# A change to a kernel

A Trainium2 kernel in raw Bass. Each change is traced through the code before it is run; then its result is given, and at the end why.

## The inputs

From the reference program:

~~~python
D_MODEL = 1024
BATCH = 1
SEQ = 1024
DEPTH = 1
CHUNK = 64
HEAD_DIM = 64
NORM_EPS = 1e-6
SB_HEADS = 4
SB_BLOCK = 128
SWA_HEADS = 4
SWA_KV_HEADS = 2
SWA_GROUP = SWA_HEADS // SWA_KV_HEADS
SWA_WINDOW = 128
SWA_WINDOW_CHUNKS = SWA_WINDOW // CHUNK
GLA_HEADS = 4
GLA_DK = 64
GLA_DV = 128
GLA_GATE_RANK = 16
GLA_GATE_TAU = 16.0
SB_W = SB_HEADS * HEAD_DIM
SWA_QW = SWA_HEADS * HEAD_DIM
SWA_KVW = SWA_KV_HEADS * HEAD_DIM
GLA_KW = GLA_HEADS * GLA_DK
GLA_VW = GLA_HEADS * GLA_DV
MIX_W = SB_W + SWA_QW + GLA_VW
IN_SPLITS = (SB_W, SB_W, SB_W, SWA_QW, SWA_KVW, SWA_KVW, GLA_KW, GLA_KW, GLA_VW, GLA_VW, GLA_GATE_RANK)
IN_W = sum(IN_SPLITS)
PEER_HEADS = 8
PEER_KEYS = 128
PEER_EXPERTS = PEER_KEYS * PEER_KEYS
PEER_DQ = 256
PEER_TOPK = 16
PEER_TOKEN_BLOCK = 128
kernel_name = "hybrid_sb_swa_gla_peer_trunk"
F32 = jnp.float32
_drawn_inputs = setup_inputs
def setup_inputs(seed: int = 0) -> dict:
    key = jax.random.key(seed)
    ks = jax.random.split(key, 20)
    n = jax.random.normal
    L, D = DEPTH, D_MODEL
    return {
        "x": n(ks[0], (BATCH, SEQ, D), F32),
        "c": n(ks[1], (BATCH, D), F32),
        "w_ada": n(ks[2], (L, D, 6 * D), F32) * (0.3 * D ** -0.5),
        "b_ada": n(ks[3], (L, 6 * D), F32) * 0.01,
        "g_norm_mix": 1.0 + 0.02 * n(ks[4], (L, D), F32),
        "w_in": n(ks[5], (L, D, IN_W), F32) * D ** -0.5,
        "g_q": 1.0 + 0.02 * n(ks[6], (L, HEAD_DIM), F32),
        "g_k": 1.0 + 0.02 * n(ks[7], (L, HEAD_DIM), F32),
        "sinks": 0.5 * n(ks[8], (L, SWA_HEADS), F32),
        "w_gla_a": n(ks[9], (L, GLA_GATE_RANK, GLA_KW), F32) * GLA_GATE_RANK ** -0.5,
        "b_gla_a": 0.01 * n(ks[10], (L, GLA_KW), F32),
        "g_mix_out": 1.0 + 0.02 * n(ks[11], (L, MIX_W), F32),
        "w_out": n(ks[12], (L, MIX_W, D), F32) * MIX_W ** -0.5,
        "g_norm_ffn": 1.0 + 0.02 * n(ks[13], (L, D), F32),
        "w_peer_q": n(ks[14], (L, D, PEER_HEADS * PEER_DQ), F32) * D ** -0.5,
        "peer_keys": n(ks[15], (L, 2, PEER_KEYS, PEER_DQ // 2), F32) * (PEER_DQ // 2) ** -0.5,
        "peer_u": n(ks[16], (L, PEER_EXPERTS, D), F32) * D ** -0.5,
        "peer_v": n(ks[17], (L, PEER_EXPERTS, D), F32),
    }
def setup_inputs(seed=0):
    import zlib
    import numpy as np
    out = dict(_drawn_inputs(seed))
    spreads = {}
    factors = {'b_ada': 3.414,
     'g_norm_mix': 6.988,
     'g_q': 8.0,
     'g_k': 8.0,
     'sinks': 8.0,
     'w_gla_a': 3.623,
     'b_gla_a': 64.0,
     'g_mix_out': 21.594,
     'g_norm_ffn': 26.198}
    for name, (base, spread) in spreads.items():
        noise = np.random.default_rng([zlib.crc32(name.encode()), seed]).standard_normal(out[name].shape)
        drawn = base * np.exp(spread * noise) if base else spread * noise
        out[name] = __import__('jax').numpy.asarray(drawn.astype(out[name].dtype))
    for name, factor in factors.items():
        out[name] = (out[name] * factor).astype(out[name].dtype)
    return out
~~~

## The kernel

This version passes the check below. Parts that the changes do not touch are left out, as marked.

~~~python
from contextlib import ExitStack
import numpy as np
import concourse.bass as bass
from concourse import mybir
F32 = mybir.dt.float32
F32R = mybir.dt.float32r
BF16 = mybir.dt.bfloat16
U32 = mybir.dt.uint32
ALU = mybir.AluOpType
ACT = mybir.ActivationFunctionType
AX = mybir.AxisListType
LINE = 512
P = 128
T = 1024
NT = T // P
D = 1024
KD = D // P
HALF = 512
EPS = 1e-6
HD = 64
H = 4
DV = 128
CHUNK = 64
NC = T // CHUNK
RANK = 16
TAU = 16.0
PH = 8
KEYS = 128
TOPK = 16
NEG = -1.0e30
SOFT_LINEAR = 30.0
NFM = 8
TMW = 256
NTM = 7
TM_SBV, TM_SWQ, TM_SWK, TM_SWV, TM_GV, TM_GG = 0, 256, 512, 640, 768, 1280
QKG = 6
SWA_ORDER = (0, 2, 1, 3)
NA = 4
NB_TILES = NT - NA
TA = NA * P
TBD = NB_TILES * P
PICKS = P * NA
class Steps:
    def __init__(self, eng, sem):
        self.eng, self.sem, self.n = eng, sem, 0
    def link(self, ins):
        self.n += 1
        ins.then_inc(self.sem, 1)
# ... lines 49 to 57 stand in the diff
        name=nc.get_next_instruction_name(), engine=mybir.EngineType.Activation, ins=[], outs=[],
        act_func_set_id=EXP_AND_LN))
def allocators(nc, ctx):
    def sb(name, shape, dt=F32):
        return ctx.enter_context(nc.sbuf_tensor(name, shape, dt, align_bytes=LINE if dt is F32R else 32))
    def ps(name, shape, dt=F32):
        return ctx.enter_context(nc.psum_tensor(name, shape, dt))
    def sem(name):
        TAKEN.append(nc.alloc_semaphore(name))
        return TAKEN[-1]
    return sb, ps, sem
class Norm:
    def __init__(self, nc, ctx, k, src, which, hi, lo, tag):
        sb, ps, sem = allocators(nc, ctx)
        self.nc, self.k, self.src, self.which, self.hi, self.lo = nc, k, src, which, hi, lo
        self.x = sb(tag + "x", [P, 4, D])
        self.square = sb(tag + "square", [P, D])
        self.ssq = sb(tag + "ssq", [P, NT])
        self.std = sb(tag + "std", [P, NT])
        self.rstd = sb(tag + "rstd", [P, NT])
        self.eps = sb(tag + "eps", [P, 1])
        self.xn = sb(tag + "xn", [P, 2, D])
        self.full = sb(tag + "full", [P, 2, KD, P])
        self.turned = ps(tag + "turned", [P, 2, KD, P])
        self.x_in = [sem(tag + f"x_in{b}") for b in range(4)]
        (self.ssq_ready, self.std_ready, self.rstd_ready, self.normed, self.turned_ready, self.full_ready,
         self.hi_ready, self.lo_ready, self.eps_ready) = map(
            sem, [tag + n for n in ("ssq_ready", "std_ready", "rstd_ready", "normed", "turned_ready", "full_ready",
                                    "hi_ready", "lo_ready", "eps_ready")])
    def columns(self, parts, n):
        per = NT // len(parts)
        return parts[n // per][:, :, n % per * P:(n % per + 1) * P]
    def load(self, sp, n):
        if n >= 4:
            sp.wait_ge(self.normed, n - 3)
        sp.dma_start(self.x[:, n % 4], self.src[n * P:(n + 1) * P, :]).then_inc(self.x_in[n % 4], 16)
    def deviation(self, act, n):
        act.wait_ge(self.x_in[n % 4], 16 * (n // 4 + 1))
        if n == 0:
            act.wait_ge(self.eps_ready, 1)
        self.nc.scalar.activation(self.square[:], self.x[:, n % 4], ACT.Square,
                                  accum_out=self.ssq[:, n:n + 1]).then_inc(self.ssq_ready, 1)
        act.wait_ge(self.ssq_ready, n + 1)
        self.nc.scalar.activation(self.std[:, n:n + 1], self.ssq[:, n:n + 1], ACT.Sqrt, bias=self.eps[:, 0:1],
                                  scale=1.0 / D).then_inc(self.std_ready, 1)
    def split_high(self, act, n):
        act.wait_ge(self.full_ready, n + 1)
        self.nc.scalar.activation(self.columns(self.hi, n), self.full[:, n % 2], ACT.Copy).then_inc(self.hi_ready, 1)
    def prepare(self, dve):
        self.nc.vector.memset(self.eps[:], EPS).then_inc(self.eps_ready, 1)
    def normalise(self, dve, n):
        dve.wait_ge(self.std_ready, n + 1)
        dve.wait_ge(self.x_in[n % 4], 16 * (n // 4 + 1))
# ... lines 111 to 125 left out
    def split_low(self, pool, n):
        pool.wait_ge(self.hi_ready, n + 1)
        self.nc.gpsimd.tensor_tensor(self.columns(self.lo, n), self.full[:, n % 2],
                                     self.columns(self.hi, n).bitcast(F32), ALU.subtract).then_inc(self.lo_ready, 1)
# ... lines 130 to 151 left out
    def on_gpsimd(self, pool):
        for n in range(NT):
            self.split_low(pool, n)
# ... lines 155 to 253 left out
def project_in(nc, k, d, hi, lo, fm, tm, wide_row):
    with ExitStack() as ctx:
# ... lines 256 to 325 left out
        with nc.Block(no_gpsimd_drain=True) as block:
# ... lines 327 to 382 left out
            def _(dve):
# ... lines 384 to 398 left out
                def take(i):
# ... lines 400 to 403 left out
                    if m in (2, 5):
                        gate = (k.gate1, k.gate2)[which][:, at]
                        nc.vector.tensor_tensor(gate, gate, row, ALU.subtract).then_inc(row_taken, 1)
                    elif m == 3:
                        nc.vector.tensor_tensor(k.shift[:, which, js], k.b_col[:, m, js], row[:, 0:HJ],
                                                ALU.subtract).then_inc(row_taken, 1)
                    else:
                        s.link(nc.vector.tensor_tensor(column[:], k.b_col[:, m, js], row[:, 0:HJ], ALU.subtract))
# ... lines 412 to 435 left out
                for n, (kind, j, wide) in enumerate(jobs):
# ... lines 437 to 440 left out
                    nc.vector.tensor_tensor(wlo[:, 0:KD * wide], raw[:, n % 2, 0:KD * wide],
                                            whi[:, n % 2, 0:KD * wide].bitcast(F32), ALU.subtract).then_inc(lo_ready, 1)
# ... lines 443 to 458 left out
            def _(pe):
# ... lines 460 to 481 left out
                for n, (kind, j, wide) in enumerate(jobs):
# ... lines 483 to 489 left out
                    if kind == "pair":
                        wh = whi[:, n % 2].rearrange("p (j k c) -> p k j c", j=2, c=TMW)
                        wl = wlo[:].rearrange("p (j k c) -> p k j c", j=2, c=TMW)
                        low_half, last_half = KD // 2 * (j % 2), j % 2 == 1
                        for i, t in enumerate(turns):
# ... lines 495 to 502 left out
                            for kk in range(KD // 2):
                                for a in (hi, lo):
                                    nc.tensor.matmul(bank(t), a[:, low_half + kk, at], wh[:, kk],
                                                     start=not last_half and kk == 0 and a is hi, stop=False)
                        pe.wait_ge(lo_ready, n + 1)
                        for i, t in enumerate(turns):
                            at = slice(t * P, (t + 1) * P)
                            for kk in range(KD // 2):
                                mm = nc.tensor.matmul(bank(t), hi[:, low_half + kk, at], wl[:, kk], start=False,
# ... lines 512 to 762 left out
def sliding_window(nc, k, d, tm, o):
    W2 = 2 * P
    with ExitStack() as ctx:
# ... lines 766 to 770 left out
        top = sb("sw_top", [P, 2, H])
# ... lines 772 to 792 left out
        with nc.Block(no_gpsimd_drain=True) as block:
# ... lines 794 to 828 left out
            def _(dve):
# ... lines 830 to 842 left out
                for m in range(NT):
# ... lines 844 to 849 left out
                    nc.vector.tensor_reduce(top[:, b], logit[:, b, :, cols(m)], AX.X, ALU.max).then_inc(raw_taken, 1)
# ... lines 851 to 853 left out
                    s.link(nc.vector.scalar_tensor_tensor(below[:, b], top[:, b], -1.0, less_sinks[:], ALU.mult, ALU.min))
# ... lines 855 to 1061 left out
class Clear:
    PIECES = 8
    def __init__(self, nc, ctx, scratch):
# ... lines 1065 to 1067 left out
        self.zero_ready, self.cleared = sem("clear_zero_ready"), sem("clear_cleared")
    def zero(self, pool):
        self.nc.gpsimd.memset(self.zeros[:], 0.0).then_inc(self.zero_ready, 1)
    def part(self, sp, which):
        each = KEYS // (2 * self.PIECES)
        sp.wait_ge(self.zero_ready, 1)
        for piece in range(which * self.PIECES, (which + 1) * self.PIECES):
            dst = self.scratch[piece * each:(piece + 1) * each].rearrange("a i t -> i a t")
            sp.dma_start(dst, self.zeros[:].unsqueeze(1).to_broadcast([P, each, TBD])).then_inc(self.cleared, 16)
    def done(self, sp):
        sp.wait_ge(self.cleared, 16 * 2 * self.PIECES)
class OutWeights:
    def __init__(self, d, first, arrived):
        self.d, self.first, self.arrived = d, first, arrived
# ... lines 1082 to 1084 left out
def project_out_and_norm(nc, k, d, o, w_out, x1, his, los, load_ahead):
    with ExitStack() as ctx:
        sb, ps, sem = allocators(nc, ctx)
        SLOTS = 3
        PIECES = 4
        KQ = KD // PIECES
        hi = sb("po_hi", [P, 2, KD, P], F32R)
        lo = sb("po_lo", [P, 2, KD, P], F32R)
        second, second_low = split_in_place(nc, ctx, "po_w_second", [P, KD, HALF])
        raw, wlo = (w_out.first[0], second), (w_out.first[1], second_low)
        whi = sb("po_whi", [P, 2, KD, HALF], F32R)
        x = sb("po_x", [P, SLOTS, D])
        ssq, std, rstd = (sb("po_" + n, [P, NT]) for n in ("ssq", "std", "rstd"))
        eps = sb("po_eps", [P, 1])
        turned = ps("po_turned", [P, 2, KD, P])
        y = ps("po_y", [P, 2, HALF])
        turned2 = ps("po_turned2", [P, KD, P])
        x_in = [sem(f"po_x_in{b}") for b in range(SLOTS)]
        turned_ready, hi_ready, lo_ready, whi_ready, wlo_ready, y_ready, gated_ready, x1_ready, stored, \
            ssq_ready, std_ready, rstd_ready, normed, turned2_ready, full_ready, hi2_ready, lo2_ready, eps_ready \
            = map(sem, ("po_turned_ready", "po_hi_ready", "po_lo_ready", "po_whi_ready", "po_wlo_ready", "po_y_ready",
                        "po_gated_ready", "po_x1_ready", "po_stored", "n2_ssq_ready", "n2_std_ready", "n2_rstd_ready",
                        "n2_normed", "n2_turned_ready", "n2_full_ready", "n2_hi_ready", "n2_lo_ready", "n2_eps_ready"))
        units = [(s, 2 * p + b) for p in range(NT // 2) for s in range(2) for b in range(2)]
        ends = [units.index((1, t)) for t in range(NT)]
        def rows(a, t):
            return a[t * P:(t + 1) * P, :]
        def columns(parts, t):
            return parts[t // NA][:, :, t % NA * P:(t % NA + 1) * P]
        def slot(t):
            return x[:, t % SLOTS]
        def blocks(t):
            return x[:, t % SLOTS].rearrange("p (k c) -> p k c", k=KD)
        with nc.Block(no_gpsimd_drain=True) as block:
            @block.sync
            def _(sp):
                w_out.load(sp, 1, raw[1])
                for t in range(NT):
                    if t >= SLOTS:
                        sp.wait_ge(lo2_ready, t - SLOTS + 1)
                    sp.dma_start(slot(t), rows(d["x"], t)).then_inc(x_in[t % SLOTS], 16)
                load_ahead(sp)
            @block.gpsimd
            def _(pool):
                def store(t):
                    pool.wait_ge(x1_ready, ends[t] + 1)
                    pool.dma_start(rows(x1, t), o[:, t]).then_inc(stored, 16)
                def split_low(t):
                    pool.wait_ge(hi2_ready, t + 1)
                    nc.gpsimd.tensor_tensor(columns(los, t), blocks(t), columns(his, t).bitcast(F32),
                                            ALU.subtract).then_inc(lo2_ready, 1)
                for p in range(0, NT, 2):
# ... lines 1137 to 1143 stand in the diff
                def split_w(s, q):
                    if q == 0:
                        act.wait_ge(w_out.arrived[s], 16)
                    at = slice(q * KQ, (q + 1) * KQ)
                    nc.scalar.activation(whi[:, s, at], raw[s][:, at], ACT.Copy).then_inc(whi_ready, 1)
                def split_high(t):
                    act.wait_ge(turned_ready, t + 1)
                    if t >= 2:
                        act.wait_ge(y_ready, ends[t - 2] + 1)
                    nc.scalar.activation(hi[:, t % 2], turned[:, t % 2], ACT.Copy).then_inc(hi_ready, 1)
                def deviation(t):
                    act.wait_ge(x1_ready, ends[t] + 1)
                    nc.scalar.activation(slot(t), o[:, t], ACT.Square, accum_out=ssq[:, t:t + 1]).then_inc(ssq_ready, 1)
                    act.wait_ge(ssq_ready, t + 1)
                    nc.scalar.activation(std[:, t:t + 1], ssq[:, t:t + 1], ACT.Sqrt, bias=eps[:, 0:1],
                                         scale=1.0 / D).then_inc(std_ready, 1)
                def modulated_high(t):
                    act.wait_ge(full_ready, t + 1)
                    nc.scalar.activation(columns(his, t), blocks(t), ACT.Copy).then_inc(hi2_ready, 1)
                split_w(0, 0)
                split_high(0)
                for q in range(1, PIECES):
                    split_w(0, q)
                split_high(1)
                for q in range(PIECES):
                    split_w(1, q)
                act.wait_ge(eps_ready, 1)
                for p in range(0, NT, 2):
                    if p:
                        modulated_high(p - 2)
                        modulated_high(p - 1)
                    for t in (p, p + 1):
                        if t + 2 < NT:
                            split_high(t + 2)
                        deviation(t)
                modulated_high(NT - 2)
                modulated_high(NT - 1)
            @block.vector
            def _(dve):
                def split_w(s, q):
                    dve.wait_ge(whi_ready, PIECES * s + q + 1)
                    at = slice(q * KQ, (q + 1) * KQ)
                    nc.vector.tensor_tensor(wlo[s][:, at], raw[s][:, at], whi[:, s, at].bitcast(F32),
                                            ALU.subtract).then_inc(wlo_ready, 1)
                def split_low(t):
                    dve.wait_ge(hi_ready, t + 1)
                    if t >= 2:
                        dve.wait_ge(y_ready, ends[t - 2] + 1)
                    nc.vector.tensor_tensor(lo[:, t % 2], turned[:, t % 2], hi[:, t % 2].bitcast(F32),
                                            ALU.subtract).then_inc(lo_ready, 1)
                def residual(n):
                    s, t = units[n]
                    at = slice(s * HALF, (s + 1) * HALF)
                    dve.wait_ge(y_ready, n + 1)
                    nc.vector.tensor_tensor(o[:, t, at], y[:, n % 2], k.gate1[:, at], ALU.mult).then_inc(gated_ready, 1)
                    dve.wait_ge(gated_ready, n + 1)
                    dve.wait_ge(x_in[t % SLOTS], 16 * (t // SLOTS + 1))
                    nc.vector.tensor_tensor(o[:, t, at], o[:, t, at], x[:, t % SLOTS, at], ALU.add).then_inc(x1_ready, 1)
                def normalise(t):
                    dve.wait_ge(std_ready, t + 1)
                    nc.vector.reciprocal(rstd[:, t:t + 1], std[:, t:t + 1]).then_inc(rstd_ready, 1)
                    dve.wait_ge(rstd_ready, t + 1)
                    nc.vector.tensor_scalar(slot(t), o[:, t], rstd[:, t:t + 1], None, ALU.mult).then_inc(normed, 1)
                def modulate(t):
                    dve.wait_ge(turned2_ready, t + 1)
                    for j in range(KD):
                        last = nc.vector.tensor_scalar(blocks(t)[:, j], turned2[:, j], k.scale[:, 1, j:j + 1],
                                                       k.shift[:, 1, j:j + 1], ALU.mult, ALU.add)
                    last.then_inc(full_ready, 1)
                nc.vector.memset(eps[:], EPS).then_inc(eps_ready, 1)
                split_w(0, 0)
                split_low(0)
                for q in range(1, PIECES):
                    split_w(0, q)
                split_low(1)
                for q in range(PIECES):
                    split_w(1, q)
                for p in range(0, NT, 2):
                    for b in range(2):
                        residual(2 * p + b)
                        if p:
                            modulate(p - 2 + b)
                    for b in range(2):
                        residual(2 * p + 2 + b)
                        if p + b + 2 < NT:
                            split_low(p + b + 2)
# ... lines 1230 to 1235 stand in the diff
                    if t >= 2:
                        pe.wait_ge(lo_ready, t - 1)
                    for j in range(KD):
                        mm = nc.tensor.transpose(turned[:, t % 2, j], o[:, t, j * P:(j + 1) * P], k.ident[:])
                    mm.then_inc(turned_ready, 1)
                def turn_normed(t):
                    pe.wait_ge(normed, t + 1)
                    if t:
                        pe.wait_ge(full_ready, t)
                    for j in range(KD):
                        mm = nc.tensor.transpose(turned2[:, j], slot(t)[:, j * P:(j + 1) * P], k.ident[:])
                    mm.then_inc(turned2_ready, 1)
                turn(0)
                turn(1)
                for n, (s, t) in enumerate(units):
                    if s == 0:
                        pe.wait_ge(lo_ready, t + 1)
                    if n >= 2:
                        pe.wait_ge(gated_ready, n - 1)
                    for kk in range(KD):
                        if t == 0 and kk % KQ == 0:
                            pe.wait_ge(wlo_ready, PIECES * s + kk // KQ + 1)
                        for a, b in ((hi, whi[:, s]), (hi, wlo[s]), (lo, whi[:, s])):
                            mm = nc.tensor.matmul(y[:, n % 2], a[:, t % 2, kk], b[:, kk],
                                                  start=kk == 0 and a is hi and b is not wlo[s],
                                                  stop=kk == KD - 1 and a is lo)
                    mm.then_inc(y_ready, 1)
                    if s == 0:
                        if t + 2 < NT:
                            turn(t + 2)
                        if t >= 2:
                            turn_normed(t - 2)
                turn_normed(NT - 2)
                turn_normed(NT - 1)
PER_HEAD = 12
LEAD = 4
class Ahead:
    def __init__(self, nc, ctx, d, hi, lo, acts, tag, inputs):
        sb, ps, sem = allocators(nc, ctx)
        self.nc, self.src, self.hi, self.lo, self.acts = nc, d["peer_u"], hi, lo, acts
        self.u, self.uhi, self.ulo = inputs.u, inputs.uhi, inputs.ulo
        self.out = sb(tag + "act", [P, 2, TA])
        self.ps = ps(tag + "dots", [P, 2, TA])
        self.u_in = [sem(tag + "u_in0"), sem(tag + "u_in1")]
        self.stored = [sem(tag + "stored0"), sem(tag + "stored1")]
        self.uhi_ready, self.ulo_ready, self.dots_ready, self.gelu_ready = (
            sem(tag + n) for n in ("uhi_ready", "ulo_ready", "dots_ready", "gelu_ready"))
    def load(self, sp, n, c):
        src = self.src[n] if isinstance(n, int) else self.src[bass.ds(n, 1)].rearrange("a p k i -> (a p) k i")
        sp.dma_start(self.u[:, c], src).then_inc(self.u_in[c], 16)
    def load_first(self, sp):
        self.load(sp, 0, 0)
        self.load(sp, 1, 1)
# ... lines 1289 to 1303 left out
    def split_low(self, dve, n, c, first):
        dve.wait_ge(self.uhi_ready, n + 1)
        if not first:
            dve.wait_ge(self.dots_ready, n - 1)
        for kk in (slice(0, KD // 2), slice(KD // 2, KD)):
            last = self.nc.vector.scalar_tensor_tensor(self.ulo[:, c, kk], self.uhi[:, c, kk].bitcast(F32), -1.0,
                                                       self.u[:, c, kk], ALU.mult, ALU.add)
        last.then_inc(self.ulo_ready, 1)
# ... lines 1312 to 1372 left out
def route(nc, k, d, hi, lo, sparse, acts, scratch, inputs, stream):
# ... lines 1374 to 1379 left out
    with ExitStack() as ctx:
# ... lines 1381 to 1386 left out
        before = sb("ro_before", [P, NB_TILES, TOPK])
# ... lines 1388 to 1392 left out
        score = sb("ro_score", [P, 2, NT, KEYS])
        rest = sb("ro_rest", [P, NT, KEYS])
        top = sb("ro_top", [P, 2, NT, TOPK])
        top_at = sb("ro_top_at", [P, 2, NT, TOPK], U32)
# ... lines 1397 to 1420 left out
        with nc.Block(no_gpsimd_drain=True) as block:
# ... lines 1422 to 1444 left out
            def _(pool):
                elements = scratch[:].rearrange("a i t -> (a i t)").unsqueeze(1)
                places = dense_place[:].rearrange("p q t -> p (q t)")
                def split(h, p):
                    pool.wait_ge(hi_ready, 2 * h + p + 1)
                    nc.gpsimd.tensor_tensor(wlo[:, p], raw[:, p], whi[:, p].bitcast(F32),
                                            ALU.subtract).then_inc(lo_ready, 1)
# ... lines 1452 to 1520 left out
            def _(act):
# ... lines 1522 to 1524 left out
                def head(h, first, last):
# ... lines 1526 to 1530 left out
                    def scores(p):
# ... lines 1532 to 1534 left out
                        nc.scalar.activation(score[:, p], s_ps[:], ACT.Copy).then_inc(score_ready, 1)
# ... lines 1536 to 1573 left out
            def _(dve):
                def gates(h, link, low_half):
                    dve.wait_ge(exp_ready, h + 1)
                    link(nc.vector.tensor_reduce(total[:], shifted[:], AX.X, ALU.add))
                    link(nc.vector.reciprocal(inverse[:], total[:]))
                    at, earlier = slice(h * TOPK, (h + 1) * TOPK), slice(0, h * TOPK)
                    nc.vector.scalar_tensor_tensor(dense_expert[:, :, at], second_key[:, NA:, at], float(KEYS),
                                                   first_key[:, NA:, at], ALU.mult, ALU.add)
                    link(nc.vector.tensor_tensor(gate[:, :, at], shifted[:],
                                                 inverse[:].unsqueeze(2).to_broadcast([P, NT, TOPK]), ALU.mult))
                    for t in range(NB_TILES):
                        nc.vector.tensor_scalar(dense_place[:, at, t], dense_expert[:, t, at], float(TBD),
                                                sparse.token[:, t:t + 1], ALU.mult, ALU.add)
                    if h == 0:
                        nc.vector.tensor_copy(dense_gate[:, :, at], gate[:, NA:, at]).then_inc(dense_ready, 1)
                        return
                    for t in range(NB_TILES):
                        shape = [P, TOPK, h * TOPK]
                        same = equal[:, 0:TOPK * h * TOPK].rearrange("p (a b) -> p a b", a=TOPK)
                        link(nc.vector.tensor_tensor(same, dense_expert[:, t, at].unsqueeze(2).to_broadcast(shape),
                                                     dense_expert[:, t, earlier].unsqueeze(1).to_broadcast(shape),
                                                     ALU.is_equal))
                        low_half()
                        link(nc.vector.tensor_tensor(same, same, gate[:, NA + t, earlier].unsqueeze(1).to_broadcast(shape),
                                                     ALU.mult))
                        link(nc.vector.tensor_reduce(before[:, t], same, AX.X, ALU.add))
                    nc.vector.tensor_tensor(dense_gate[:, :, at], gate[:, NA:, at], before[:], ALU.add).then_inc(dense_ready, 1)
                def head(h, first, final=False):
                    low = [2 if first else LEAD]
                    def low_half(count=1):
                        for _ in range(count):
                            n = low[0]
                            ahead.split_low(dve, PER_HEAD * h + n, n % 2, False)
                            low[0] += 1
                    def top16(values, at, source, left, lows, ending=0):
                        for i in range(2):
                            src = left if i else source
                            part = slice(8 * i, 8 * i + 8)
                            for t in range(NT):
                                last = nc.vector.max(values[:, t, part], src[:, t])
                            low_half(lows)
                            link(last)
                            for t in range(NT):
                                last = nc.vector.max_index(at[:, t, part], values[:, t, part], src[:, t])
                            if i == 0:
                                for t in range(NT):
                                    last = nc.vector.match_replace(left[:, t], values[:, t, part], src[:, t], LOWEST)
                            low_half(lows or ending)
                            link(last)
                    if not first:
                        gates(h - 1, link, low_half)
                        if h == 1:
                            low_half(4)
# ... lines 1627 to 1633 stand in the diff
                                                       top[:, 0, :, a:z].unsqueeze(3).to_broadcast([P, NT, z - a, wide]),
                                                       top[:, 1, :, 0:wide].unsqueeze(2).to_broadcast([P, NT, z - a, wide]),
                                                       ALU.add)
                    link(last)
                    top16(best, best_at, cand, cand_rest, 1 if first else 0, 0 if first else 1)
                    nc.vector.tensor_scalar(half_at[:, 0], best_at[:], 4, None, ALU.logical_shift_right)
                    nc.vector.tensor_scalar(half_at[:, 1], best_at[:], 2, None, ALU.logical_shift_right)
                    link(nc.vector.tensor_scalar(mask[:], best_at[:], float(WIDE), float(TOPK - SHORT), ALU.is_lt, ALU.mult))
                    nc.vector.tensor_scalar(mask[:], mask[:], SHORT - 1, None, ALU.bitwise_or)
                    nc.vector.tensor_copy(half[:, 0], half_at[:, 0])
                    link(nc.vector.tensor_scalar(short_row[:], half_at[:, 1], float(ROWS - WIDE // SHORT), None, ALU.add))
                    nc.vector.tensor_tensor(shifted[:], best[:], best[:, :, 0:1].to_broadcast([P, NT, TOPK]),
                                            ALU.subtract).then_inc(shifted_ready, 1)
                    nc.vector.tensor_tensor(half[:, 0], half[:, 0], short_row[:], ALU.max)
# ... lines 1648 to 1654 stand in the diff
                        link(nc.vector.tensor_tensor(pick[:], pick[:],
                                                     top_key[:, p].unsqueeze(2).to_broadcast([P, NT, TOPK, TOPK]),
                                                     ALU.mult))
                        link(nc.vector.tensor_reduce(dst[:, :, bass.ds(h * TOPK, TOPK)], pick[:], AX.X, ALU.add))
                    assert low[0] == PER_HEAD + LEAD + (4 if final else 0), low
                for c in range(2):
                    ahead.split_low(dve, c, c, True)
                links = [0]
                def link(ins):
                    links[0] += 1
                    ins.then_inc(vec, 1)
                    dve.wait_ge(vec, links[0])
                    dve.nop(nofuse=True)
                dve.wait_ge(const_in, 32)
                dve.wait_ge(token_ready, 1)
                for h in range(PH):
                    head(h, h == 0, h == PH - 1)
                low = [PH * PER_HEAD + LEAD + 4]
                def low_half():
                    ahead.split_low(dve, low[0], low[0] % 2, False)
                    low[0] += 1
                low_half()
                gates(PH - 1, link, low_half)
                while low[0] < KEYS - 2:
                    low_half()
                nc.vector.scalar_tensor_tensor(expert[:], second_key[:, 0:NA], float(KEYS), first_key[:, 0:NA],
                                               ALU.mult, ALU.add).then_inc(expert_ready, 1)
                dve.wait_ge(expert_ready, 1)
                nc.vector.tensor_copy(sparse.row[:].rearrange("p q t -> p t q"), expert[:])
                for t in range(NA):
                    nc.vector.tensor_scalar(sparse.place[:, :, t], expert[:, t], float(TA), sparse.token[:, t:t + 1],
                                            ALU.mult, ALU.add)
                nc.vector.tensor_copy(sparse.gate[:].rearrange("p q t -> p t q"), gate[:, 0:NA])
                for n in range(KEYS - 2, KEYS):
                    ahead.split_low(dve, n, n % 2, False)
                dve.wait_ge(ahead.dots_ready, KEYS - 1)
                stream.low_u(dve, 0, 0)
RING = 8
def experts(nc, k, d, hi, lo, total, scratch, acts, sparse, x1, result, stream):
    CH = KEYS
    ST = CH // 2
    NY = 2 * NB_TILES
    HELD = NY // 4
    ADDED = NY - HELD
    PER = PICKS // ST
    assert PER == RING
    with ExitStack() as ctx:
        sb, ps, sem = allocators(nc, ctx)
        u, uhi, ulo, v = stream.u, stream.uhi, stream.ulo, stream.v
        vhi = sb("ex_vhi", [P, 2, 2, D], F32R)
        vlo = sb("ex_vlo", [P, 2, 2, D], F32R)
        g = sb("ex_g", [P, 2, TBD])
# ... lines 1707 to 1728 left out
        which = sparse.row[:].rearrange("p q t -> p (q t)")
# ... lines 1730 to 1961 left out
                        last = nc.vector.tensor_tensor(total[:, t], total[:, t], k.gate2[:], ALU.mult)
                    last.then_inc(gated, 1)
                    dve.wait_ge(gated, t + 1)
                    dve.wait_ge(x1_in[t], 16)
                    nc.vector.tensor_tensor(total[:, t], total[:, t], ring[:, t], ALU.add).then_inc(result_ready, 1)
                weigh_picks(ST - 1, 1, ST // 2 - 1)
                for j in range(2 * PER):
                    add_row(ST - 1, j, False)
                    if j % 2 and j // 2 < ADDED:
                        add(ST - 1, j // 2, False)
                dve.wait_ge(row_added, 2 * PICKS)
                for t in range(NT):
                    if t == NA:
                        dve.wait_ge(held_ready, HELD * ST)
                        dve.wait_ge(y_added, ADDED * ST)
                    finish(t)
class Kept:
    pass
class Sparse:
    def __init__(self, nc, ctx):
        def sb(name, shape, dt=F32):
            return ctx.enter_context(nc.sbuf_tensor(name, shape, dt, side="right"))
        self.token = sb("sp_token", [P, NA])
        self.row = sb("sp_row", [P, P, NA], U32)
        self.place = sb("sp_place", [P, P, NA], U32)
        self.gate = sb("sp_gate", [P, P, NA])
def trunk(nc, d, out):
    TAKEN.clear()
    x1 = nc.dram_tensor("x1_scratch", [T, D], F32)
    gates = nc.dram_tensor("gate_scratch", [KEYS, P, TBD], F32)
    acts = nc.dram_tensor("act_scratch", [KEYS, P, TA], F32)
    with ExitStack() as ctx:
        sb, ps, sem = allocators(nc, ctx)
        k = Kept()
        k.ident = sb("ident", [P, P])
        k.shift, k.scale = sb("shift", [P, 2, KD]), sb("scale", [P, 2, KD])
        k.gate2 = sb("gate2", [P, D])
        with ExitStack() as mix:
            def sbm(name, shape, dt=F32):
                return mix.enter_context(nc.sbuf_tensor(name, shape, dt, side="right"))
            k.gate1 = sbm("gate1", [P, D])
            k.c_act, k.b_col, k.g_col = sbm("c_act", [P, KD]), sbm("b_col", [P, 6, KD]), sbm("g_col", [P, 2, KD])
            k.late_column = sbm("late_column", [P, KD // 2])
            names = ("ident", "neg_tri", "neg_ones", "sb_far", "sb_near")
            with ExitStack() as parts:
                sbp = allocators(nc, parts)[0]
                k.neg_tri, k.neg_ones, k.sb_far, k.sb_near = (sbp(n, [P, P]) for n in names[1:])
                constants = tuple(zip((k.ident, k.neg_tri, k.neg_ones, k.sb_far, k.sb_near), names))
                with ExitStack() as normed:
                    hi, lo = (normed.enter_context(nc.sbuf_tensor(n, [P, KD, T], F32R, side="right", align_bytes=LINE))
                              for n in ("h_hi", "h_lo"))
                    adaln_and_norm(nc, k, d, constants, hi, lo)
                    fm = sbp("fm", [P, NFM, T])
# ... lines 2015 to 2020 stand in the diff
                k.mix_gain = sbp("mix_gain", [P, D])
                w_out = OutWeights(d, split_in_place(nc, mix, "w_out_first", [P, KD, HALF], "right"), [sem(f"w_out_arrived{s}") for s in range(2)])
                sliding_window(nc, k, d, tm, o)
                stick_breaking(nc, k, d, fm, tm, o, w_out, clear)
            hi_b, lo_b = sb("h2_hi_b", [P, KD, TBD], F32R), sb("h2_lo_b", [P, KD, TBD], F32R)
            picks = ctx.enter_context(ExitStack())
            sbp = allocators(nc, picks)[0]
            hi_a, lo_a = sbp("h2_hi_a", [P, KD, TA], F32R), sbp("h2_lo_a", [P, KD, TA], F32R)
# ... lines 2029 to 2035 stand in the diff
        routing.close()
        picks.close()
        total = sb("total", [P, NT, D])
        experts(nc, k, d, hi_b, lo_b, total, gates, acts, sparse, x1, out, stream)
def _layout(inputs):
    def rep(a, shape):
        return np.ascontiguousarray(np.broadcast_to(a, shape))
    def col(a):
        return np.ascontiguousarray(np.asarray(a).reshape(-1, P).T)
    x = {n: np.asarray(a) for n, a in inputs.items()}
    order = np.array(SWA_ORDER)
    w_in = x["w_in"][0]
    cuts = np.cumsum([0, 256, 256, 256, 256, 128, 128, 256, 256, 512, 512, RANK])
    sb_q, sb_k, sb_v, sw_q, sw_k, sw_v, gl_q, gl_k, gl_v, gl_g, gl_r = (
        w_in[:, a:b] for a, b in zip(cuts[:-1], cuts[1:]))
    sw_q = sw_q.reshape(D, H, HD)[:, order].reshape(D, H * HD)
    def blocks(w, wide):
        return np.ascontiguousarray(w.reshape(KD, P, -1, wide).transpose(2, 1, 0, 3).reshape(-1, P, KD * wide))
    b_ada = x["b_ada"][0].reshape(6, D)
    s_idx, t_idx = np.arange(P)[:, None], np.arange(P)[None, :]
    t_pos, key_pos = np.arange(P)[:, None], np.arange(2 * P)[None, :] - P
    chunk_gap = t_pos // CHUNK - np.floor_divide(key_pos, CHUNK)
    slopes = 2.0 ** (-8.0 * np.arange(1, H + 1) / H)
    dist = np.abs(t_pos - key_pos)
    bias = np.where(((chunk_gap == 0) | (chunk_gap == 1))[:, None, :], -slopes[None, :, None] * dist[:, None, :], NEG)
    f = np.float32
    return {
        "x": x["x"][0], "w_ada": x["w_ada"][0], "w_out": x["w_out"][0],
        "c_col": col(x["c"][0]),
        "b_ada_col": np.ascontiguousarray(b_ada.reshape(6, KD, P).transpose(2, 0, 1)),
        "b_gate_rep": rep(b_ada[[2, 5]][None], (P, 2, D)),
        "g_norm_col": np.ascontiguousarray(np.stack([col(x["g_norm_mix"][0]), col(x["g_norm_ffn"][0])], 1)),
        "w_in_fm": blocks(np.concatenate([sb_q, sb_k, gl_q, gl_k], 1), P),
        "w_in_lr": blocks(gl_r, RANK)[0],
        "w_in_tm": blocks(np.concatenate([sb_v, sw_q, sw_k, sw_v, gl_v, gl_g], 1), TMW),
        "qk_gain_rep": rep(np.stack([x["g_q"][0]] * 4 + [x["g_k"][0]] * 2)[None], (P, 6, HD)),
        "swa_bias": bias.astype(f),
        "sinks_rep": rep(x["sinks"][0][None], (P, H)),
        "w_gla_a": x["w_gla_a"][0], "b_gla_col": col(x["b_gla_a"][0]),
        "chunk_fresh": rep((np.arange(T) % CHUNK != 0).astype(f)[None], (P, T)),
        "gla_near": ((s_idx <= t_idx) & (s_idx // CHUNK == t_idx // CHUNK)).astype(np.uint32),
        "g_mix_rep": rep(x["g_mix_out"][0][None], (P, D)),
        "w_peer_q": np.ascontiguousarray(x["w_peer_q"][0].reshape(KD, P, PH, 2, P).transpose(2, 1, 3, 0, 4)),
        "peer_keys_T": np.ascontiguousarray(x["peer_keys"][0].transpose(2, 0, 1)),
        "iota_rep": rep(np.arange(P, dtype=f)[None], (P, P)),
        "peer_u": np.ascontiguousarray(x["peer_u"][0].reshape(KEYS, KEYS, KD, P).transpose(1, 3, 2, 0)),
        "peer_v": np.ascontiguousarray(x["peer_v"][0].reshape(KEYS, KEYS, D).transpose(1, 0, 2)),
        "ident": np.eye(P, dtype=f), "neg_ones": np.full((P, P), -1.0, f),
        "neg_tri": np.where(s_idx >= t_idx, -1.0, 0.0).astype(f),
        "sb_far": np.where(s_idx >= t_idx, NEG, 0.0).astype(f), "sb_near": (s_idx < t_idx).astype(f),
    }
def kernel(**inputs):
# ... lines 2088 to 2098 left out
~~~

## The check

Each version is built for the chip and then run in the instruction-level simulator with its race detector on. The run must end, and the outputs must be finite and agree with the reference within bounds. A version can fail by a data race, a semaphore race, a deadlock, NaN or inf, wrong values, a read of memory that it has not written, or a refusal by the build. The simulator fills memory that was never written with NaN and refuses most reads of bytes that still belong to an earlier tile.

## Change 1, to the kernel above

~~~diff
--- before.py
+++ after.py
@@ -49,9 +49,10 @@
         self.eng.wait_ge(self.sem, self.n)
 TAKEN = []
 def recycle(nc):
+    cleared = [s.num for s in TAKEN]
     nc.clear_and_free_semaphores(list(TAKEN))
+    nc.reset_free_semaphores([n for n in nc.free_semaphores if n not in cleared] + cleared)
     TAKEN.clear()
-    nc.all_engine_barrier()
 EXP_AND_LN = 6
 def load_exp_and_ln(nc):
     nc.scalar.add_instruction(mybir.InstLoadActFuncSet(
@@ -1137,7 +1138,8 @@
                     store(p)
                     store(p + 1)
                     split_low(p)
-                    split_low(p + 1)
+                    if p + 2 < NT:
+                        split_low(p + 1)
                 pool.wait_ge(stored, 16 * NT)
             @block.scalar
             def _(act):
@@ -1230,6 +1232,9 @@
                         normalise(p + b)
                 modulate(NT - 2)
                 modulate(NT - 1)
+                dve.wait_ge(hi2_ready, NT)
+                nc.vector.tensor_tensor(columns(los, NT - 1), blocks(NT - 1), columns(his, NT - 1).bitcast(F32),
+                                        ALU.subtract)
             @block.tensor
             def _(pe):
                 def turn(t):
@@ -1627,7 +1632,7 @@
                     dve.wait_ge(score_ready, 2 * h + 2)
                     dve.nop(nofuse=True)
                     for p in range(2):
-                        top16(top[:, p], top_at[:, p], score[:, p], rest, 1 if first or not p else 0)
+                        top16(top[:, p], top_at[:, p], score[:, p], rest, 1 if first or final or not p else 0)
                     nc.vector.tensor_copy(top_key[:], top_at[:]).then_inc(score_used, 1)
                     for part, a, z, wide in ((cand[:, :, 0:WIDE], 0, ROWS, TOPK), (cand[:, :, WIDE:], ROWS, TOPK, SHORT)):
                         last = nc.vector.tensor_tensor(part.rearrange("p t (a b) -> p t a b", b=wide),
@@ -1648,7 +1653,7 @@
                     link(nc.vector.tensor_tensor(half_at[:, 1], best_at[:], mask[:], ALU.bitwise_and))
                     link(nc.vector.tensor_copy(half[:, 1], half_at[:, 1]))
                     for p, dst in ((0, first_key), (1, second_key)):
-                        low_half(3 if final else 1)
+                        low_half()
                         link(nc.vector.tensor_tensor(pick[:], half[:, p].unsqueeze(3).to_broadcast([P, NT, TOPK, TOPK]),
                                                      iota[:].unsqueeze(1).unsqueeze(1).to_broadcast([P, NT, TOPK, TOPK]),
                                                      ALU.is_equal))
@@ -2015,6 +2020,7 @@
                     tm = sbp("tm", [P, NT, NTM * TMW])
                     wide_row = sbp("wide_row", [P, T])
                     project_in(nc, k, d, hi, lo, fm, tm, wide_row)
+                recycle(nc)
                 o = sbm("mix_out", [P, NT, D])
                 clear = Clear(nc, parts, gates)
                 gated_linear(nc, k, d, fm, tm, wide_row, o, clear)
@@ -2029,7 +2035,6 @@
             routing = picks.enter_context(ExitStack())
             first = RouteInputs(nc, routing, d)
             project_out_and_norm(nc, k, d, o, w_out, x1, (hi_a, hi_b), (lo_a, lo_b), first.load)
-        recycle(nc)
         sparse = Sparse(nc, ctx)
         stream = ExpertInputs(nc, ctx, d)
         route(nc, k, d, (hi_a, hi_b), (lo_a, lo_b), sparse, acts, gates, first, stream)
~~~

### Trace

1. The hunks in order.
- `recycle`: notes `s.num` of every taken semaphore, clears and frees them, reorders the free list with the cleared numbers last, and drops `nc.all_engine_barrier()`.
- `project_out_and_norm`, GpSimd: `split_low(p + 1)` is skipped for p = 6, so t = 7 is dropped.
- Same, DVE tail: waits `hi2_ready` at NT, then subtracts for t = 7 into `los`, with no increment.
- `route`, DVE `head`: lows for p = 1 become 1 in the final head.
- Same: `low_half(3 if final else 1)` becomes `low_half()`.
- `trunk`: `recycle(nc)` is added after `project_in`.
- `trunk`: `recycle(nc)` is removed before `Sparse`.

2. Can a clear overtake a wait of the old phases? `recycle` is called after `project_in` has returned, so its `with nc.Block(...)` has closed, and the adaln phase ended before that. Every printed wait on those semaphores precedes the clear. Whether a left-out object keeps an adaln or `project_in` semaphore for later cannot be seen. `Clear` and the `OutWeights` `arrived` semaphores are made after the new call, so they stay out of `TAKEN` at that point.

3. Can a new increment meet the clear, now that no barrier follows it? The expression `[n for n in nc.free_semaphores if n not in cleared] + cleared` puts the cleared numbers at the back, so never-used numbers go out first if allocation takes from the front. The old program allocated adaln, `project_in`, `gated_linear`, `sliding_window`, `stick_breaking` and `project_out_and_norm` with no recycle between them. So the numbers left after `project_in` are enough for the next four phases. A cleared number can come back in `route` at the earliest, after four more Blocks. The clear is unordered only with instructions that do not use its semaphores. The end of the list from which allocation takes is builder behaviour not shown; the written order makes sense only for the front.

4. Do the semaphores suffice without the late recycle? The Trainium skill's overview gives 256 per NeuronCore. Formerly adaln through `project_out_and_norm` was one set, and `route` with `experts` the other. Now the second set also holds the four middle phases. `project_out_and_norm` takes 3 + 18 = 21 and `Ahead` 2 + 2 + 4 = 8. The other counts are left out, so the total cannot be formed; nothing printed shows it over the limit.

5. What did the late `recycle` order besides semaphores? It stood between `project_out_and_norm` and `route`. Among the accesses that end there are x1 stores, slot loads and splits. The stores are closed by `pool.wait_ge(stored, 16 * NT)`: 8 stores of 16 give 128. The slot loads are closed by `dve.wait_ge(x_in[t % SLOTS], ...)` in `residual`. The splits need the next step.

6. `split_low(6)` is now GpSimd's last compute instruction, and its increment makes `lo2_ready` 7. The SP engine waits at most `t - SLOTS + 1` = 5, so nobody waits for 6 or 7. Can the PE in `route` read `los` before it lands, or the next owner overwrite `po_x`? The Block is opened with `no_gpsimd_drain=True`, which raises the suspicion. Against it, an all-engine barrier in this framework is a leader/follower drain plus wait over the five engines, and a Block's end brings the engines together. The flag's exact scope is not printed. `Norm.on_gpsimd` likewise has `split_low` as its last printed instruction before a Block end, though its caller is left out. This remains a risk without a line that proves the failure.

7. The new DVE subtract. Its wait is `hi2_ready` >= 8. ACT makes the eighth increment in `modulated_high(NT - 1)`, which waits `full_ready` 8, and DVE gives that in `modulate(NT - 1)`, issued just before. There is no cycle. That chain also orders the DVE writes of `blocks(7)` before the DVE read. Slot 7 % 3 = 1 is not loaded again.

8. Operands: `columns(los, 7)` is `los[1][:, :, 384:512]`, shape [128, 8, 128]; `blocks(7)` and `columns(his, 7)` have the same shape. All are in SBUF and start at partition 0, so the two-input quadrant hazard on the skill's VectorE page does not arise. Writing F32R from a DVE subtract matches `lo` in the same phase. GpSimd no longer touches that slice, so each column block has one writer. The missing increment matters to nobody inside the Block, and DVE is not the engine exempted from the drain.

9. GpSimd loop: p = 0 does t = 0, 1; p = 2 does 2, 3; p = 4 does 4, 5; p = 6 does 6 only. SP's waits at t = 3 to 7 need 1 to 5, which are all supplied.

10. `route` counts. `top16` with lows 1 calls four halves; with lows 0 and ending 1, two.
- First head: 2 + 4 + 4 + 4 + 2 = 16, as asserted.
- Middle head: 4, gates 4 (head 1 gets `low_half(4)`), p = 0 gives 4, p = 1 gives 0, best gives 2, the key loop gives 2: 16.
- Final head, old: 4 + 4 + 4 + 0 + 2 + 6 = 20.
- Final head, new: 4 + 4 + 4 + 4 + 2 + 2 = 20, which meets 12 + 4 + 4.
The tail's `low = [PH * PER_HEAD + LEAD + 4]` therefore still continues at the next n, with the same parity for `ulo`.

11. Does the earlier placement deadlock? In the final head, `shifted_ready` is incremented with low at 18 instead of 14. DVE then needs `uhi_ready` up to 84 + 18 and `dots_ready` up to 84 + 16 before it releases `shifted_ready`. If ACT waits for `shifted_ready` before producing those four `uhi` chunks, there is a cycle. ACT's `head(h, first, last)` body and the PE order are left out. The final head has no next-head scores to wait for, so the space that `score_used` guards elsewhere is free there. The question stays undecided.

12. Does link order suffer? `low_half` is called inside `top16` between the DVE `max` instructions and `link(last)`, as for p = 0. The `link` wait covers DVE completion before `max_index` reads `values`. `ulo` is separate from `rest` and `top`, so the added halves alter no routing data.

13. Weighing. The counts, shapes, slot reuse and ordered reuse of semaphores all close. The riskiest new access is the last `los` piece written by DVE and read by `route`; `dve.wait_ge(hi2_ready, NT)` orders its inputs, and the Block end orders its output. The main remaining ways to fail are a hang from ACT's unseen order in the final head, then GpSimd's `split_low(6)` crossing the Block end, then the semaphore total. None is shown by the printed lines, so the forecast is that the version will pass.

Verdict before the run: it passes the check (chance of passing: 66 in 100).

### Result

The version failed with a data race.

~~~text
RaceCondition: Single-core race (core 0)
READ(h2_lo_b) without proper synchronization with prior op WRITE(h2_lo_b) which is Pool instruction #158, but this READ is only synchronized with Pool instructions through #157.
Prior Instruction I-4611 :  PL TensorTensor wait:S[n2_hi_ready]>=6 out=[dt.float32r@h2_lo_b_set+128:[[4096, 128], [512, 8], [1, 128]]] in=[dt.float32@po_x_set+2048:[[3072, 128], [1, 1024]], dt.float32@h2_hi_b_set+128:[[4096, 128], [512, 8], [1, 128]]] op=AluOpType.subtract  update:S[n2_lo_ready]++1
Current Instruction I-7569 :  PE Matmult out=[dt.float32@ro_q_ps_set+512:[[1024, 128], [1, 512]]] in=[dt.float32r@h2_lo_b_set:[[4096, 128], [1, 512]], dt.float32r@ro_whi_set:[[2048, 128], [1, 128]]] start_tensor_calc=False stop_tensor_calc=False tile_size=(128, 128) tile_position=(0, 0) 
~~~

## Trying a fix

Pool #158 waits `n2_hi_ready` >= 6 and writes `h2_lo_b` at +128, so it is `split_low(5)`; #157 is `split_low(4)`. The PE line is a `route` matmul that reads `lo`. SP's last `lo2_ready` wait, for t = 7, needs 5, hence covers only t = 0 to 4. `pool.wait_ge(stored, 16 * NT)` covers the stores, not the subtracts, and `no_gpsimd_drain=True` leaves Pool compute out of the Block end. Removing the late `recycle(nc)` took away the ordering that had followed. `split_low(6)` is exposed too. A repair must wait for all seven Pool increments before that Block ends. Pool is the place: it holds up no other engine's loop. The moved `recycle` can stay; DVE's t = 7 piece is outside the exemption.

~~~diff
--- before.py
+++ after.py
@@ -1142,4 +1142,5 @@
                         split_low(p + 1)
                 pool.wait_ge(stored, 16 * NT)
+                pool.wait_ge(lo2_ready, NT - 1)
             @block.scalar
             def _(act):
~~~

Pool issues `split_low` for t = 0 to 6, seven increments, so `NT - 1` = 7 is reached and cannot hang. The Block end then carries their completion to PE and to the next owner of `po_x`. No space or semaphore is added. The remaining risks are the DVE piece, if the Block end does not order it, and ACT's left-out order in the final `route` head, which the first fault may have hidden. Both look less likely than a pass. Chance of passing: 83 in 100.

The patched version passed the check.

The run shows that one Pool wait on `lo2_ready` for `NT - 1` is enough for the check, which found no second fault behind the first: neither the DVE piece nor the final head of `route` failed. The try's "must wait ... before that Block ends" was too strict: a later wait or barrier would do as well if it came before `route` first reads `los` and before the next owner writes the bytes of `po_x`. The patched version was not run on a chip. The patch cures the fault and keeps every line of the change. It gives up only the freedom of the last Pool splits to run past the Block end.

## Why change 1 failed

The Trainium skill's GPSIMD page says that an instruction's completion gates only what waits on its semaphore. A Block end without the Pool drain is no such wait, so the increments above SP's highest count ordered nothing outside Pool.

In the kernel before change 1, `recycle(nc)` with its `nc.all_engine_barrier()` stood before `route`. The change removed both there, and which of them protected the write was not run separately.

On a chip, PE could read stale `lo`. Not run.

The trace in hindsight. Step 6 asked the right question and left it as "a risk without a line that proves the failure". It counted correctly that SP waits for at most 5 and that "nobody waits for 6 or 7". It then set against the suspicion that "a Block's end brings the engines together". That was assumed for a Block which says `no_gpsimd_drain=True`, and bringing sequencers together is not completion of Pool's writes. It also leaned on `Norm.on_gpsimd` ending the same way, which proves nothing, because its caller and any waits there are left out.

Step 6 looked only at `split_low(6)`, though its own 5 leaves `split_low(5)` uncovered as well, and that is the one reported. Step 13 then let "the Block end orders its output" carry the pass. For the DVE piece the patched version bears that out, but for the Pool pieces it fails. Step 13 also called the DVE piece "the riskiest new access" and ranked the Pool split below a hang, although step 8 had already read the flag as exempting GpSimd from the drain.

Putting four printed things together would have pointed to the race: the highest wait on `lo2_ready`, the number of Pool splits, the flag, and the removed call before `route`.

To carry over. When a change removes a barrier or semaphore recycle after a Block opened with `no_gpsimd_drain=True`, compare the number of Pool compute increments with the highest wait on them. A Pool read or write whose increment lies above that wait is unordered with the next phase's use of the same bytes, unless another wait, a drain or a barrier orders it.
